# Gated RG-LRU and pooling block with convolutional feed-forward layer

A Trainium2 kernel in Tile, and a series of changes to it. Each change is traced through the code, then its result is given.

The kernel keeps activations channel-major, 128 channels by 512 positions, and walks a job list `JOBS` whose weight blocks arrive in `ORDER`, eight to a chunk. Each chunk and each activation is split into a high and a low F32R part, and `mm` adds three products of these parts in PSUM. TensorE multiplies, VectorE evacuates, scans, pools and convolves, ScalarE evaluates the activation functions, and GpSimd sums squares for the first two norms. Slots come from the rotating tags `T` (59), `W` (6), `raw`, `hi`, `lo` (4 each) and `ps` (8). Tile's tracked dependencies order all of it, and `keep_in_program_order` fixes the sequence of chosen instructions.

## The reference

~~~python
import jax, jax.numpy as jnp
from jax import lax
import numpy as np
D_MODEL = 1024
BATCH = 1
SEQ = 512
DEPTH = 1
LRU_WIDTH = D_MODEL * 5 // 4
LRU_HEADS = 10
LRU_HEAD_DIM = LRU_WIDTH // LRU_HEADS
LRU_C = 8.0
LRU_CONV = 4
POOL_WIDTH = D_MODEL
POOL_WINDOWS = (2, 4, 8, 16)
POOL_GROUPS = len(POOL_WINDOWS)
POOL_GROUP_DIM = POOL_WIDTH // POOL_GROUPS
N_BRANCHES = 2
IN_WIDTH = LRU_WIDTH + POOL_WIDTH + N_BRANCHES * D_MODEL
D_FF = D_MODEL * 11 // 4
FFN_CONV = 3
RMS_EPS = 1e-6
kernel_name = "hybrid_rglru_pool_gated_merge_block"
def rms_norm(x, g):
    x32 = x.astype(jnp.float32)
    y = x32 * lax.rsqrt(jnp.mean(x32 * x32, axis=-1, keepdims=True) + RMS_EPS)
    return (y * g.astype(jnp.float32)).astype(x.dtype)
def depthwise_conv(x, w, b, left):
    k_width = w.shape[0]
    s = x.shape[1]
    xp = jnp.pad(x, ((0, 0), (left, k_width - 1 - left), (0, 0)))
    y = b
    for k in range(k_width):
        y = y + w[k] * xp[:, k:k + s]
    return y
def block_diag(x, w, b):
    bsz, s, _ = x.shape
    h, i, j = w.shape
    y = jnp.einsum('bshi,hij->bshj', x.reshape(bsz, s, h, i), w)
    return y.reshape(bsz, s, h * j) + b
def _lin_combine(left, right):
    a_l, b_l = left
    a_r, b_r = right
    return a_l * a_r, a_r * b_l + b_r
def rglru_direction(xc, wa, ba, wx, bx, lam, reverse):
    x32 = xc.astype(jnp.float32)
    r = jax.nn.sigmoid(block_diag(xc, wa, ba).astype(jnp.float32))
    i = jax.nn.sigmoid(block_diag(xc, wx, bx).astype(jnp.float32))
    log_a = -LRU_C * r * jax.nn.softplus(-lam.astype(jnp.float32))
    a = jnp.exp(log_a)
    b_in = jnp.sqrt(-jnp.expm1(2.0 * log_a)) * (i * x32)
    _, h = lax.associative_scan(_lin_combine, (a, b_in), axis=1, reverse=reverse)
    return h
def multiscale_pool(u):
    bsz, s, width = u.shape
    u32 = u.astype(jnp.float32)
    csum = jnp.concatenate([jnp.zeros((bsz, 1, width), jnp.float32),
                            jnp.cumsum(u32, axis=1)], axis=1)
    t = jnp.arange(s)
    outs = []
    for g, w in enumerate(POOL_WINDOWS):
        sl = slice(g * POOL_GROUP_DIM, (g + 1) * POOL_GROUP_DIM)
        cg = csum[..., sl]
        lo = jnp.clip(t - w // 2, 0, s - 1)
        hi = jnp.clip(t + w // 2 - 1, 0, s - 1)
        win_sum = jnp.take(cg, hi + 1, axis=1) - jnp.take(cg, lo, axis=1)
        count = (hi - lo + 1).astype(jnp.float32)[None, :, None]
        outs.append(win_sum / count - u32[..., sl])
    return jnp.concatenate(outs, axis=-1).astype(u.dtype)
def setup_inputs(seed: int = 0) -> dict:
    key = jax.random.key(seed)
    ks = jax.random.split(key, 32)
    f32 = jnp.float32
    L = DEPTH
    def nrm(k, shape, scale):
        return jax.random.normal(k, shape, f32) * scale
    def gain(k, shape):
        return 1.0 + 0.05 * jax.random.normal(k, shape, f32)
    def lru_lambda(k):
        u = jax.random.uniform(k, (L, LRU_WIDTH), f32, 0.9, 0.999)
        s = u ** (1.0 / LRU_C)
        return jnp.log(s) - jnp.log1p(-s)
    return {
        "x": jax.random.normal(ks[0], (BATCH, SEQ, D_MODEL), f32),
        "g_mix": gain(ks[1], (L, D_MODEL)),
        "w_in": nrm(ks[2], (L, D_MODEL, IN_WIDTH), D_MODEL ** -0.5),
        "b_gate": nrm(ks[3], (L, N_BRANCHES * D_MODEL), 0.01),
        "conv_a_w": nrm(ks[4], (L, LRU_CONV, LRU_WIDTH), LRU_CONV ** -0.5),
        "conv_a_b": nrm(ks[5], (L, LRU_WIDTH), 0.01),
        "wa_f": nrm(ks[6], (L, LRU_HEADS, LRU_HEAD_DIM, LRU_HEAD_DIM), LRU_HEAD_DIM ** -0.5),
        "ba_f": nrm(ks[7], (L, LRU_WIDTH), 0.01),
        "wx_f": nrm(ks[8], (L, LRU_HEADS, LRU_HEAD_DIM, LRU_HEAD_DIM), LRU_HEAD_DIM ** -0.5),
        "bx_f": nrm(ks[9], (L, LRU_WIDTH), 0.01),
        "lam_f": lru_lambda(ks[10]),
        "wa_b": nrm(ks[11], (L, LRU_HEADS, LRU_HEAD_DIM, LRU_HEAD_DIM), LRU_HEAD_DIM ** -0.5),
        "ba_b": nrm(ks[12], (L, LRU_WIDTH), 0.01),
        "wx_b": nrm(ks[13], (L, LRU_HEADS, LRU_HEAD_DIM, LRU_HEAD_DIM), LRU_HEAD_DIM ** -0.5),
        "bx_b": nrm(ks[14], (L, LRU_WIDTH), 0.01),
        "lam_b": lru_lambda(ks[15]),
        "w_pool": nrm(ks[16], (L, POOL_GROUPS, POOL_GROUP_DIM, POOL_GROUP_DIM), POOL_GROUP_DIM ** -0.5),
        "b_pool": nrm(ks[17], (L, POOL_WIDTH), 0.01),
        "pool_scale": gain(ks[18], (L, POOL_WIDTH)),
        "p_a": nrm(ks[19], (L, LRU_WIDTH, D_MODEL), LRU_WIDTH ** -0.5),
        "p_b": nrm(ks[20], (L, POOL_WIDTH, D_MODEL), POOL_WIDTH ** -0.5),
        "w_out": nrm(ks[21], (L, D_MODEL, D_MODEL), D_MODEL ** -0.5),
        "g_ffn": gain(ks[22], (L, D_MODEL)),
        "w_up": nrm(ks[23], (L, D_MODEL, 2 * D_FF), D_MODEL ** -0.5),
        "conv_f_w": nrm(ks[24], (L, FFN_CONV, 2 * D_FF), FFN_CONV ** -0.5),
        "conv_f_b": nrm(ks[25], (L, 2 * D_FF), 0.01),
        "w_down": nrm(ks[26], (L, D_FF, D_MODEL), D_FF ** -0.5),
        "g_final": gain(ks[27], (D_MODEL,)),
    }
def reference(x, g_mix, w_in, b_gate, conv_a_w, conv_a_b, wa_f, ba_f, wx_f, bx_f, lam_f,
              wa_b, ba_b, wx_b, bx_b, lam_b, w_pool, b_pool, pool_scale, p_a, p_b, w_out,
              g_ffn, w_up, conv_f_w, conv_f_b, w_down, g_final):
    for l in range(DEPTH):
        h = rms_norm(x, g_mix[l])
        proj = h @ w_in[l]
        u_a = proj[..., :LRU_WIDTH]
        u_b = proj[..., LRU_WIDTH:LRU_WIDTH + POOL_WIDTH]
        gate_logits = proj[..., LRU_WIDTH + POOL_WIDTH:] + b_gate[l]
        xa = depthwise_conv(u_a, conv_a_w[l], conv_a_b[l], LRU_CONV // 2)
        h_fwd = rglru_direction(xa, wa_f[l], ba_f[l], wx_f[l], bx_f[l], lam_f[l], False)
        h_bwd = rglru_direction(xa, wa_b[l], ba_b[l], wx_b[l], bx_b[l], lam_b[l], True)
        y_a = (h_fwd + h_bwd).astype(x.dtype) @ p_a[l]
        pooled = multiscale_pool(u_b)
        y_b = (block_diag(pooled, w_pool[l], b_pool[l]) * pool_scale[l]) @ p_b[l]
        gates = jax.nn.sigmoid(gate_logits.astype(jnp.float32)).astype(x.dtype)
        merged = gates[..., :D_MODEL] * y_a + gates[..., D_MODEL:] * y_b
        x = x + merged @ w_out[l]
        h = rms_norm(x, g_ffn[l])
        up = depthwise_conv(h @ w_up[l], conv_f_w[l], conv_f_b[l], FFN_CONV // 2)
        act = jax.nn.gelu(up[..., :D_FF], approximate=True) * up[..., D_FF:]
        x = x + act @ w_down[l]
    return rms_norm(x, g_final)
_drawn_inputs = setup_inputs
def setup_inputs(seed=0):
    import zlib
    import numpy as np
    out = dict(_drawn_inputs(seed))
    spreads = {}
    factors = {'b_gate': 24.698,
     'ba_f': 64.0,
     'bx_f': 51.981,
     'ba_b': 64.0,
     'bx_b': 53.661,
     'b_pool': 8.0,
     'conv_f_b': 7.939}
    for name, (base, spread) in spreads.items():
        noise = np.random.default_rng([zlib.crc32(name.encode()), seed]).standard_normal(out[name].shape)
        drawn = base * np.exp(spread * noise) if base else spread * noise
        out[name] = __import__('jax').numpy.asarray(drawn.astype(out[name].dtype))
    for name, factor in factors.items():
        out[name] = (out[name] * factor).astype(out[name].dtype)
    return out
~~~

## The kernel

This version passes the check below.

~~~python
from contextlib import ExitStack
import numpy as np
import concourse.bass as bass
import concourse.tile as tile
from concourse import mybir
from concourse._compat import with_exitstack
F32 = mybir.dt.float32
F32R = mybir.dt.float32r
AF = mybir.ActivationFunctionType
ALU = mybir.AluOpType
P = 128
S = 512
D = 1024
KD = D // P
NH = 10
NF = 22
NF1 = 11
EPS = 1e-6
WINDOWS = (2, 4, 8, 16)
UNITS = 8
NST = 7
TAIL = 256
SLOT = 0.65
CONV_LEAD = 20.0
HEAD_GAP = 8.0
LRU_LAG = 15.0
LRU_GAP = 9.0
POOL_LEAD = 12.0
HEAD_AT = [48.0, 80.0, 112.0, 144.0, 176.0]
M_UB = 10
M_GA = 18
M_GB = 26
COLS = {}
_n = 0
for _name, _w in (
    ("g_mix", 8), ("b_gate", 16), ("conv_a_w", 40), ("conv_a_b", 10),
    ("ba_f", 10), ("bx_f", 10), ("ba_b", 10), ("bx_b", 10), ("lam_f", 10), ("lam_b", 10),
    ("b_pool", 8), ("pool_scale", 8), ("g_ffn", 8), ("conv_f_w", 132), ("conv_f_b", 44),
    ("g_final", 8), ("edge", 26),
):
    COLS[_name] = _n
    _n += _w
NCOLS = _n
def make_jobs():
    jobs = [("start",)]
    fill = [("proj", M) for M in range(NST, M_UB)]
    ub = [("proj", M_UB + m) for m in range(8)]
    gb = [("proj", M_GB + m) for m in range(8)]
    pb = [("pb", m) for m in range(8)]
    pool = [("pool", g) for g in range(4)]
    fill += ub[:4] + pool[:1] + ub[4:6] + pool[1:2] + ub[6:] + pool[2:3] + gb[:1] + pool[3:] + gb[1:2]
    for m in range(8):
        fill += pb[m : m + 1] + gb[m + 2 : m + 3]
    fill += [("proj", M_GA + m) for m in range(8)]
    side = []
    for j in range(0, NH, 2):
        t = HEAD_AT[j // 2]
        side += [(t - CONV_LEAD, 2, ("conv", j)), (t - CONV_LEAD + 5.0, 2, ("conv", j + 1))]
        side += [(t, 1, ("head", j)), (t + HEAD_GAP, 1, ("head", j + 1))]
        side += [(t + HEAD_GAP + LRU_LAG, 0, ("lru", j))]
        side += [(t + HEAD_GAP + LRU_LAG + LRU_GAP, 0, ("lru", j + 1))]
    clock = 0.0
    starts = {}
    for f in fill:
        starts[f] = clock
        clock += 4.0 * SLOT if f[0] == "pool" else 8.0 * SLOT
    side += [(starts["pool", g] - POOL_LEAD, 3, ("plsplit", g)) for g in range(4)]
    side.sort()
    for f in fill:
        while side and side[0][0] <= starts[f]:
            jobs.append(side.pop(0)[2])
        jobs.append(f)
    jobs += [x[2] for x in side]
    jobs += [("pa",), ("wout",), ("up2",)]
    for c in range(2, NF):
        jobs.append(("up", c))
        if c == NF1 + 1:
            jobs += [("down1", m) for m in range(8)]
    jobs += [("down2a",)] + [("down2", m) for m in range(2, 6)] + [("down2z",)]
    return jobs
def job_units(job):
    n = job[0]
    if n == "start":
        return [("w_in", k, m) for k in range(KD) for m in range(NST)]
    if n in ("conv", "plsplit", "lru"):
        return []
    if n == "proj":
        return [("w_in", k, job[1]) for k in range(KD)]
    if n == "head":
        return [(w, job[1]) for w in ("wa_f", "wx_f", "wa_b", "wx_b")]
    if n == "pool":
        return [("w_pool", job[1], k, m) for m in range(2) for k in range(2)]
    if n == "pb":
        return [("p_b", k, job[1]) for k in range(KD)]
    if n == "pa":
        return [("p_a", k, m) for k in range(6) for m in range(8)] + [
            ("p_a", k, m) for m in range(8) for k in range(6, NH)
        ]
    if n == "wout":
        return [("w_out", k, m) for k in range(4) for m in range(8)] + [
            ("w_out", k, m) for m in range(8) for k in range(4, 8)
        ]
    if n == "up2":
        return [("w_up", k, m) for k in range(KD) for m in (0, NF, 1, NF + 1)]
    if n == "up":
        return [("w_up", k, m) for m in (job[1], NF + job[1]) for k in range(KD)]
    if n == "down1":
        return [("w_down", k, job[1]) for k in range(NF1)]
    if n == "down2a":
        return [("w_down", k, m) for k in range(NF1, NF) for m in (0, 1)]
    if n == "down2":
        return [("w_down", k, job[1]) for k in range(NF1, NF)]
    if n == "down2z":
        return [("w_down", k, m) for m in (6, 7) for k in range(NF1, NF)]
    raise ValueError(n)
JOBS = make_jobs()
ORDER = [u for j in JOBS for u in job_units(j)]
POS = {u: i for i, u in enumerate(ORDER)}
NCHUNK = len(ORDER) // UNITS
assert len(ORDER) == NCHUNK * UNITS and len(POS) == len(ORDER)
@with_exitstack
def block_kernel(ctx: ExitStack, tc: tile.TileContext, xT, wts, cst, outT):
    nc = tc.nc
    cp = ctx.enter_context(tc.tile_pool(name="cp", bufs=1))
    wp = ctx.enter_context(tc.tile_pool(name="wp", bufs=1))
    up = ctx.enter_context(tc.tile_pool(name="up", bufs=1))
    lp = ctx.enter_context(tc.tile_pool(name="lp", bufs=1))
    pp = ctx.enter_context(tc.tile_pool(name="pp", bufs=1))
    psp = ctx.enter_context(tc.tile_pool(name="psp", bufs=8, space=bass.MemoryType.PSUM))
    seq = [0]
    def T(dt=F32, name="t"):
        seq[0] += 1
        return up.tile([P, S], dt, tag="T", name=f"{name}_{seq[0]}", bufs=59)
    def W(name="w"):
        seq[0] += 1
        return lp.tile([P, 2, S], F32, tag="W", name=f"{name}_{seq[0]}", bufs=6)
    def PS(name="ps"):
        seq[0] += 1
        return psp.tile([P, S], F32, tag="ps", name=f"{name}_{seq[0]}", bufs=8)
    consts = cp.tile([P, NCOLS], F32, name="consts")
    ones = cp.tile([P, P], F32, name="ones")
    rstd1 = cp.tile([P, S], F32, tag="rstd", name="rstd1", bufs=1)
    eps = cp.tile([P, 1], F32, name="eps")
    warm = cp.tile([P, S], mybir.dt.bfloat16, name="warm")
    def col(name, i):
        c = COLS[name] + i
        return consts[:, c : c + 1]
    nc.vector.memset(warm, 0.0)
    nc.vector.memset(eps, EPS)
    tblw = cp.tile([P, 1], F32, name="tblw")
    nc.scalar.activation(tblw, eps, AF.Exp)
    nc.gpsimd.memset(ones, 1.0)
    raws, his, los = {}, {}, {}
    pinned = [True]
    class Pinned:
        def __getattr__(self, name):
            return lambda *a, **k: pin(getattr(nc.vector, name)(*a, **k))
    ve = Pinned()
    def pin(ins):
        if pinned[0]:
            tc.keep_in_program_order(ins)
    def fetch(c):
        raws[c] = wp.tile([P, UNITS * P], F32, tag="raw", name=f"raw_{c}", bufs=4)
        n = UNITS * P // (2 if c == 0 else 1)
        for s in range(0, UNITS * P, n):
            nc.sync.dma_start(raws[c][:, s : s + n], wts[c][:, s : s + n])
    def cut(c):
        raw = raws.pop(c)
        hi = wp.tile([P, UNITS * P], F32R, tag="hi", name=f"hi_{c}", bufs=4)
        lo = wp.tile([P, UNITS * P], F32R, tag="lo", name=f"lo_{c}", bufs=4)
        n = UNITS * P // (2 if c == 0 else 1)
        for i in range(0, UNITS * P, n):
            s = slice(i, i + n)
            pin(nc.scalar.activation(hi[:, s], raw[:, s], AF.Copy))
            pin(nc.vector.tensor_tensor(lo[:, s], raw[:, s], hi[:, s], op=ALU.subtract))
        his[c], los[c] = hi, lo
    AHEAD = 3
    fetched, ready = [0], [0]
    def need(c, ahead=AHEAD):
        while fetched[0] < min(NCHUNK, c + 1 + ahead):
            fetch(fetched[0])
            fetched[0] += 1
        while ready[0] < min(NCHUNK, c + 1 + ahead):
            cut(ready[0])
            ready[0] += 1
    def unit(u):
        c, i = divmod(POS[u], UNITS)
        need(c, AHEAD if c >= NST else 0)
        s = slice(i * P, (i + 1) * P)
        return his[c][:, s], los[c][:, s]
    def mm(ps, u, x, start, stop, cols=slice(0, S)):
        wh, wl = unit(u)
        xh, xl = x[0][:, cols], x[1][:, cols]
        o = ps[:, cols]
        nc.tensor.matmul(o, wh, xh, start=start, stop=False)
        nc.tensor.matmul(o, wh, xl, start=False, stop=False)
        nc.tensor.matmul(o, wl, xh, start=False, stop=stop)
    def split(t, name, g=None):
        hi, lo = T(F32R, name + "h"), T(F32R, name + "l")
        if g is None:
            pin(nc.scalar.activation(hi, t, AF.Copy))
            pin(nc.vector.tensor_tensor(lo, t, hi, op=ALU.subtract))
        else:
            pin(nc.scalar.activation(hi, t, AF.Copy, scale=g))
            pin(nc.vector.scalar_tensor_tensor(
                lo, in0=t, scalar=g, in1=hi.bitcast(F32), op0=ALU.mult, op1=ALU.subtract
            ))
        return hi, lo
    def row_rstd(ssq, rstd):
        ps = PS("ssq")
        nc.tensor.matmul(ps, ones, ssq, start=True, stop=True)
        std = T(F32, "std")
        nc.scalar.activation(std, ps, AF.Sqrt, scale=1.0 / D, bias=eps)
        nc.vector.reciprocal(rstd, std)
    nc.sync.dma_start(consts, cst)
    wps = PS("warm")
    for _ in range(10):
        nc.tensor.matmul(wps, warm[:, 0:P], warm, start=True, stop=True)
    c4 = cp.tile([P, 20], F32, name="c4")
    c8n = cp.tile([P, 20], F32, name="c8n")
    bps = cp.tile([P, 8], F32, name="bps")
    hbg = cp.tile([P, 16], F32, name="hbg")
    hbx = cp.tile([P, 20], F32, name="hbx")
    def derived():
        for dst, n, w in ((hbg, "b_gate", 16), (hbx[:, 0:NH], "bx_f", NH), (hbx[:, NH:], "bx_b", NH)):
            c = COLS[n]
            ve.tensor_scalar(dst, consts[:, c : c + w], 0.5, None, op0=ALU.mult)
        lam = consts[:, COLS["lam_f"] : COLS["lam_f"] + 20]
        tmp = [cp.tile([P, 20], F32, name=f"tmp{i}") for i in range(5)]
        ab, ee, zz, z2, acc = tmp
        ve.tensor_scalar(ab, lam, -1.0, None, op0=ALU.mult)
        ve.tensor_tensor(ab, ab, lam, op=ALU.max)
        pin(nc.scalar.activation(ee, ab, AF.Exp, scale=-1.0))
        ve.tensor_scalar(zz, ee, 2.0, None, op0=ALU.add)
        ve.reciprocal(zz, zz)
        ve.tensor_tensor(zz, zz, ee, op=ALU.mult)
        ve.tensor_tensor(z2, zz, zz, op=ALU.mult)
        ve.memset(acc, 1.0 / 17.0)
        for n in (15, 13, 11, 9, 7, 5, 3, 1):
            ve.tensor_tensor(acc, acc, z2, op=ALU.mult)
            ve.tensor_scalar(acc, acc, 1.0 / n, None, op0=ALU.add)
        ve.tensor_tensor(acc, acc, zz, op=ALU.mult)
        ve.tensor_scalar(ab, lam, -1.0, 0.0, op0=ALU.mult, op1=ALU.max)
        ve.scalar_tensor_tensor(acc, in0=acc, scalar=2.0, in1=ab, op0=ALU.mult, op1=ALU.add)
        ve.tensor_scalar(c4, acc, 4.0, None, op0=ALU.mult)
        ve.tensor_scalar(c8n, acc, -8.0, None, op0=ALU.mult)
        ve.tensor_tensor(
            bps, consts[:, COLS["b_pool"] : COLS["b_pool"] + 8],
            consts[:, COLS["pool_scale"] : COLS["pool_scale"] + 8], op=ALU.mult,
        )
    xs = []
    banks = [PS(f"st{m}") for m in range(NST)]
    xts = []
    for k in range(KD):
        xt = T(F32, "xt")
        nc.sync.dma_start(xt, xT[k])
        xts.append(xt)
        if k < 4:
            fetch(k)
    fetched[0] = 4
    ssq = T(F32, "ssq")
    def square(k):
        sq = ssq if k == 0 else T(F32, "sq")
        pin(nc.scalar.activation(sq, xts[k], AF.Square))
        if k:
            nc.gpsimd.tensor_tensor(ssq, ssq, sq, op=ALU.add)
    for k in range(KD):
        xs.append(split(xts[k], "x", col("g_mix", k)))
        if k < 4:
            need(k, 0)
        if k == 3:
            derived()
        if k > 1:
            square(k - 2)
    square(KD - 2)
    square(KD - 1)
    for k in range(KD):
        need(min(k, NST - 1), 0)
        for m in range(NST):
            mm(banks[m], ("w_in", k, m), xs[k], k == 0, k == KD - 1)
        if k == KD - 2:
            row_rstd(ssq, rstd1)
    pinned[0] = False
    def evac(ps, name):
        t = T(F32, name)
        nc.vector.tensor_tensor(t, ps, rstd1, op=ALU.mult)
        return t
    def conv(dst, src, names, i, nt, left, ntap):
        wn, bn = names
        nc.scalar.activation(dst, src, AF.Identity, scale=col(wn, left * nt + i), bias=col(bn, i))
        for k in range(ntap):
            o = k - left
            if o == 0:
                continue
            a, b = max(0, -o), S - max(0, o)
            nc.vector.scalar_tensor_tensor(
                dst[:, a:b], in0=src[:, a + o : b + o], scalar=col(wn, k * nt + i),
                in1=dst[:, a:b], op0=ALU.mult, op1=ALU.add,
            )
    ua = [evac(banks[m], f"ua{m}") for m in range(NST)]
    hsum = [None] * NH
    xas, pend = {}, {}
    def head_conv(j):
        xa = T(F32, f"xa{j}")
        conv(xa, ua[j], ("conv_a_w", "conv_a_b"), j, NH, 2, 4)
        xas[j] = xa, split(xa, f"xa{j}")
    def head(j):
        xa, x = xas.pop(j)
        r, i, s = W("r"), W("i"), W("s")
        for d, dn in enumerate("fb"):
            ps = PS(f"hr{j}{dn}")
            mm(ps, ("wa_" + dn, j), x, True, True)
            nc.scalar.activation(r[:, d, :], ps, AF.Sigmoid, bias=col("ba_" + dn, j))
            ps = PS(f"hi{j}{dn}")
            mm(ps, ("wx_" + dn, j), x, True, True)
            c = slice(d * NH + j, d * NH + j + 1)
            nc.scalar.activation(i[:, d, :], ps, AF.Tanh, bias=hbx[:, c], scale=0.5)
        for d in range(2):
            c = slice(d * NH + j, d * NH + j + 1)
            nc.scalar.activation(s[:, d, :], r[:, d, :], AF.Tanh, scale=c4[:, c])
        pend[j] = xa, r, i, s
        if j % 2:
            for h in (j - 1, j):
                r = pend[h][1]
                for d in range(2):
                    c = slice(d * NH + h, d * NH + h + 1)
                    tc.keep_in_program_order(
                        nc.scalar.activation(r[:, d, :], r[:, d, :], AF.Exp, scale=c8n[:, c])
                    )
            for h in (j - 1, j):
                s = pend[h][3]
                tc.keep_in_program_order(nc.scalar.activation(s, s, AF.Sqrt, scale=0.25))
            tc.keep_in_program_order(nc.scalar.activation(tblw, s[:, 0, 0:1], AF.Sigmoid))
    def lru(j):
        xa, r, i, s = pend.pop(j)
        for d in range(2):
            nc.vector.scalar_tensor_tensor(
                i[:, d, :], in0=i[:, d, :], scalar=1.0, in1=xa, op0=ALU.add, op1=ALU.mult
            )
        nc.vector.scalar_tensor_tensor(s, in0=r, scalar=1.0, in1=s, op0=ALU.add, op1=ALU.mult)
        nc.vector.tensor_tensor(s, s, i, op=ALU.mult)
        nc.vector.tensor_tensor_scan(
            i[:, 0, :], r[:, 0, :], s[:, 0, :], 0.0, op0=ALU.mult, op1=ALU.add
        )
        def rev(t):
            a = t[:, 1, :]
            return bass.AP(a.tensor, a.offset + S - 1, [a.ap[0], [-1, S]])
        nc.vector.tensor_tensor_scan(rev(i), rev(r), rev(s), 0.0, op0=ALU.mult, op1=ALU.add)
        h = T(F32, f"h{j}")
        nc.vector.tensor_tensor(h, i[:, 0, :], i[:, 1, :], op=ALU.add)
        hsum[j] = h
    PAD = 16
    PW = S + 2 * PAD
    ubuf = [pp.tile([P, PW], F32, name=f"ub{n}") for n in range(3)]
    wbuf = [pp.tile([P, PW], F32, name=f"wb{n}") for n in range(2)]
    for t in ubuf:
        nc.gpsimd.memset(t[:, 0:PAD], 0.0)
        nc.gpsimd.memset(t[:, PAD + S : PW], 0.0)
    pooled = [None] * 8
    def window(m, ps):
        w = WINDOWS[m // 2]
        u = ubuf[m % 3]
        nc.vector.tensor_tensor(u[:, PAD : PAD + S], ps, rstd1, op=ALU.mult)
        src, n, step = u, 0, 1
        lo, hi = PAD - 8, PAD + S + 8
        nc.vector.tensor_tensor(
            wbuf[0][:, lo:hi], u[:, lo - 1 : hi - 1], u[:, lo:hi], op=ALU.add
        )
        cur, n, sh = wbuf[0], 2, 1
        while n < w:
            lo, hi = lo + sh, hi - sh
            nxt = wbuf[1] if cur is wbuf[0] else wbuf[0]
            nc.vector.tensor_tensor(
                nxt[:, lo:hi], cur[:, lo - sh : hi - sh], cur[:, lo + sh : hi + sh], op=ALU.add
            )
            cur, n, sh = nxt, n * 2, sh * 2
        e0 = COLS["edge"] + sum(v - 1 for v in WINDOWS[: m // 2])
        h = w // 2
        nc.vector.tensor_tensor(
            cur[:, PAD : PAD + h], cur[:, PAD : PAD + h], consts[:, e0 : e0 + h], op=ALU.mult
        )
        if h > 1:
            nc.vector.tensor_tensor(
                cur[:, PAD + S - h + 1 : PAD + S], cur[:, PAD + S - h + 1 : PAD + S],
                consts[:, e0 + h : e0 + 2 * h - 1], op=ALU.mult,
            )
        p = T(F32, f"pooled{m}")
        nc.vector.scalar_tensor_tensor(
            p, in0=cur[:, PAD : PAD + S], scalar=1.0 / w, in1=u[:, PAD : PAD + S],
            op0=ALU.mult, op1=ALU.subtract,
        )
        pooled[m] = p
    gates = [None] * 16
    hs = [None] * NH
    pls = {}
    po = [None] * 8
    yb = [None] * 8
    def run(job):
        n = job[0]
        if n == "proj":
            M = job[1]
            ps = PS(f"proj{M}")
            for k in range(KD):
                mm(ps, ("w_in", k, M), xs[k], k == 0, k == KD - 1)
            if M < M_UB:
                ua.append(evac(ps, f"ua{M}"))
            elif M < M_GA:
                window(M - M_UB, ps)
            else:
                g = evac(ps, f"g{M}")
                c = M - M_GA
                nc.scalar.activation(g, g, AF.Tanh, bias=hbg[:, c : c + 1], scale=0.5)
                gates[M - M_GA] = g
                if M < M_GB and M - M_GA < 4:
                    k = M - M_GA
                    hs[k] = split(hsum[k], f"h{k}")
        elif n == "conv":
            head_conv(job[1])
        elif n == "head":
            head(job[1])
        elif n == "lru":
            lru(job[1])
        elif n == "plsplit":
            g = job[1]
            for k in range(2):
                pls[g, k] = split(pooled[2 * g + k], "pl")
        elif n == "pool":
            g = job[1]
            x = [pls.pop((g, k)) for k in range(2)]
            for m in range(2):
                c = 2 * g + m
                ps = PS("pool")
                for k in range(2):
                    mm(ps, ("w_pool", g, k, m), x[k], k == 0, k == 1)
                t = T(F32, "po")
                nc.scalar.activation(
                    t, ps, AF.Identity, scale=col("pool_scale", c), bias=bps[:, c : c + 1]
                )
                po[c] = split(t, "po")
        elif n == "pb":
            m = job[1]
            ps = PS("pb")
            for k in range(KD):
                mm(ps, ("p_b", k, m), po[k], k == 0, k == KD - 1)
            t = gates[8 + m]
            nc.vector.scalar_tensor_tensor(
                t, in0=t, scalar=1.0, in1=ps, op0=ALU.add, op1=ALU.mult
            )
            yb[m] = t
    def mixed(name, xsrc, kouter, ktot, done):
        bk = [PS(f"{name}{m}") for m in range(8)]
        for k in range(kouter):
            for m in range(8):
                mm(bk[m], (name, k, m), xsrc(k), k == 0, False)
        for m in range(8):
            for k in range(kouter, ktot):
                mm(bk[m], (name, k, m), xsrc(k), False, k == ktot - 1)
            done(m, bk[m])
    for job in JOBS[1:]:
        if job[0] == "pa":
            break
        run(job)
    merged = [None] * 8
    def hsrc(k):
        for i in range(min(k + 3, NH)):
            if hs[i] is None:
                hs[i] = split(hsum[i], f"h{i}")
        return hs[k]
    def merge(m, ps):
        t = gates[m]
        nc.vector.scalar_tensor_tensor(t, in0=t, scalar=1.0, in1=ps, op0=ALU.add, op1=ALU.mult)
        nc.vector.tensor_tensor(t, t, yb[m], op=ALU.add)
        merged[m] = split(t, f"mg{m}", 0.5)
    mixed("p_a", hsrc, 6, NH, merge)
    x1 = [None] * 8
    x1g = [None] * 8
    ssq2 = T(F32, "ssq2")
    rstd2 = cp.tile([P, S], F32, tag="rstd", name="rstd2", bufs=1)
    def resid(m, ps):
        xr = T(F32, "xr")
        nc.sync.dma_start(xr, xT[m])
        nc.vector.tensor_tensor(xr, xr, ps, op=ALU.add)
        x1[m] = xr
        x1g[m] = split(xr, f"x1g{m}", col("g_ffn", m))
        sq = ssq2 if m == 0 else T(F32, "sq")
        nc.scalar.activation(sq, xr, AF.Square)
        if m:
            nc.gpsimd.tensor_tensor(ssq2, ssq2, sq, op=ALU.add)
    mixed("w_out", lambda k: merged[k], 4, KD, resid)
    act = [None] * NF
    def ffn(c, psg, psv):
        u, v = W("fu"), W("fv")
        for n, ps in enumerate((psg, psv)):
            nc.vector.tensor_tensor(u[:, n, :], ps, rstd2, op=ALU.mult)
            conv(v[:, n, :], u[:, n, :], ("conv_f_w", "conv_f_b"), n * NF + c, 2 * NF, 1, 3)
        nc.scalar.activation(v[:, 0, :], v[:, 0, :], AF.Gelu_apprx_tanh)
        t = T(F32, "act")
        nc.vector.tensor_tensor(t, v[:, 0, :], v[:, 1, :], op=ALU.mult)
        act[c] = split(t, f"act{c}")
    bk = [PS("up2") for _ in range(4)]
    for k in range(KD):
        for n, m in enumerate((0, NF, 1, NF + 1)):
            mm(bk[n], ("w_up", k, m), x1g[k], k == 0, k == KD - 1)
    for c in range(2, NF):
        pair = []
        for m in (c, NF + c):
            ps = PS("up")
            for k in range(KD):
                mm(ps, ("w_up", k, m), x1g[k], k == 0, k == KD - 1)
            pair.append(ps)
            if m == 2:
                row_rstd(ssq2, rstd2)
                ffn(0, bk[0], bk[1])
                ffn(1, bk[2], bk[3])
        ffn(c, *pair)
        if c == NF1 + 1:
            for m in range(8):
                ps = PS("dn")
                for k in range(NF1):
                    mm(ps, ("w_down", k, m), act[k], k == 0, k == NF1 - 1)
                nc.vector.tensor_tensor(x1[m], x1[m], ps, op=ALU.add)
    tc.keep_in_program_order(nc.scalar.activation(tblw, eps, AF.Sqrt))
    ssq3 = T(F32, "ssq3")
    rstd3 = cp.tile([P, S], F32, tag="rstd", name="rstd3", bufs=1)
    std3 = T(F32, "std3")
    def final(m, ps, cols=slice(0, S), between=None):
        ve.tensor_tensor(x1[m][:, cols], x1[m][:, cols], ps[:, cols], op=ALU.add)
        sq = ssq3 if m == 0 else T(F32, "sq")
        nc.scalar.activation(sq[:, cols], x1[m][:, cols], AF.Square)
        if between:
            between()
        if m:
            ve.tensor_tensor(ssq3[:, cols], ssq3[:, cols], sq[:, cols], op=ALU.add)
    bk = [PS("dn") for _ in range(2)]
    for k in range(NF1, NF):
        for m in range(2):
            mm(bk[m], ("w_down", k, m), act[k], k == NF1, k == NF - 1)
    for m in range(2):
        final(m, bk[m])
    for m in range(2, 6):
        ps = PS("dn")
        for k in range(NF1, NF):
            mm(ps, ("w_down", k, m), act[k], k == NF1, k == NF - 1)
        final(m, ps)
    def finish(cols, between=None):
        ps = PS("ssq3")
        nc.tensor.matmul(ps[:, cols], ones, ssq3[:, cols], start=True, stop=True)
        nc.scalar.activation(std3[:, cols], ps[:, cols], AF.Sqrt, scale=1.0 / D, bias=eps)
        if between:
            between()
        ve.reciprocal(rstd3[:, cols], std3[:, cols])
    def store(cols, ms):
        for m in ms:
            y = T(F32, "y")
            ve.scalar_tensor_tensor(
                y[:, cols], in0=x1[m][:, cols], scalar=col("g_final", m), in1=rstd3[:, cols],
                op0=ALU.mult, op1=ALU.mult,
            )
            (nc.sync if m % 2 else nc.scalar).dma_start(outT[m][:, cols], y[:, cols])
    pinned[0] = True
    lefts, rights = slice(0, TAIL), slice(TAIL, S)
    for cols in (lefts, rights):
        for m in (6, 7):
            ps = PS("dnz")
            for k in range(NF1, NF):
                mm(ps, ("w_down", k, m), act[k], k == NF1, k == NF - 1, cols)
                if cols is rights and m == 6 and k == NF1 + 4:
                    finish(lefts)
            if cols is rights and m == 7:
                final(m, ps, cols, lambda: store(lefts, (5, 6)))
            else:
                final(m, ps, cols)
            if cols is rights and m == 6:
                store(lefts, range(5))
    finish(rights, lambda: store(lefts, (7,)))
    store(rights, range(8))
def kernel(
    x, g_mix, w_in, b_gate, conv_a_w, conv_a_b, wa_f, ba_f, wx_f, bx_f, lam_f,
    wa_b, ba_b, wx_b, bx_b, lam_b, w_pool, b_pool, pool_scale, p_a, p_b, w_out,
    g_ffn, w_up, conv_f_w, conv_f_b, w_down, g_final,
):
    import concourse.bacc as _bacc
    import concourse.tile as _tile
    from concourse.bass_utils import run_bass_kernel_spmd as _run
    mats = {
        "w_in": w_in[0], "p_a": p_a[0], "p_b": p_b[0], "w_out": w_out[0],
        "w_up": w_up[0], "w_down": w_down[0],
    }
    heads = {"wa_f": wa_f[0], "wx_f": wx_f[0], "wa_b": wa_b[0], "wx_b": wx_b[0]}
    mats = {n: np.asarray(a) for n, a in mats.items()}
    heads = {n: np.asarray(a) for n, a in heads.items()}
    pool = np.asarray(w_pool[0])
    def block(u):
        if u[0] in heads:
            return heads[u[0]][u[1]]
        if u[0] == "w_pool":
            _, g, k, m = u
            return pool[g, k * P : (k + 1) * P, m * P : (m + 1) * P]
        n, k, m = u
        return mats[n][k * P : (k + 1) * P, m * P : (m + 1) * P]
    wts = np.stack(
        [
            np.concatenate([block(u) for u in ORDER[c * UNITS : (c + 1) * UNITS]], axis=1)
            for c in range(NCHUNK)
        ]
    )
    vecs = {
        "g_mix": g_mix, "b_gate": b_gate, "conv_a_w": conv_a_w, "conv_a_b": conv_a_b,
        "ba_f": ba_f, "bx_f": bx_f, "ba_b": ba_b, "bx_b": bx_b, "lam_f": lam_f, "lam_b": lam_b,
        "b_pool": b_pool, "pool_scale": pool_scale, "g_ffn": g_ffn, "conv_f_w": conv_f_w,
        "conv_f_b": conv_f_b, "g_final": g_final,
    }
    parts = [np.asarray(vecs[n]).reshape(-1, P).T for n in COLS if n != "edge"]
    edge = []
    for w in WINDOWS:
        h = w // 2
        edge += [w / (t + h) for t in range(h)]
        edge += [w / (S - t + h) for t in range(S - h + 1, S)]
    parts.append(np.broadcast_to(np.array(edge, np.float32), (P, len(edge))))
    cst = np.ascontiguousarray(np.concatenate(parts, axis=1))
    xT = np.ascontiguousarray(np.asarray(x)[0].T).reshape(KD, P, S)
    nc = _bacc.Bacc("TRN2", target_bir_lowering=False, num_devices=1)
    arrays = {"xT": xT, "wts": wts, "cst": cst}
    args = [
        nc.dram_tensor(n, a.shape, mybir.dt.from_np(a.dtype), kind="ExternalInput").ap()
        for n, a in arrays.items()
    ]
    args.append(nc.dram_tensor("outT", (KD, P, S), F32, kind="ExternalOutput").ap())
    with _tile.TileContext(nc) as tc:
        block_kernel(tc, *args)
    r = _run(nc, [arrays], core_ids=[0])
    y = r.results[0]["outT"].reshape(D, S)
    return np.ascontiguousarray(y.T).reshape(1, S, D)
~~~

## The check

Each version is built for the chip and then run in the instruction-level simulator with its race detector on. The run must end, and the outputs must be finite and agree with the reference within bounds. A version can fail by a data race (a PSUM bank conflict among them), a semaphore race, a deadlock, NaN or inf, wrong values, a read of memory that it has not written, or a refusal by the build. The simulator fills memory that was never written with NaN and refuses most reads of bytes that still belong to an earlier tile. Tile gives a tile its slot at its first write; tiles of one tag take their slots in the order in which the code first writes them, while other ready work may be reordered; a deadlock over slots is found when the kernel is built.

## Change 1, to the kernel above

~~~diff
--- before.py
+++ after.py
@@ -21,12 +21,12 @@
 NST = 7
 TAIL = 256
 SLOT = 0.65
-CONV_LEAD = 20.0
-HEAD_GAP = 8.0
-LRU_LAG = 15.0
+CONV_LEAD = 18.0
+HEAD_GAP = 5.0
+LRU_LAG = 12.0
 LRU_GAP = 9.0
 POOL_LEAD = 12.0
-HEAD_AT = [48.0, 80.0, 112.0, 144.0, 176.0]
+HEAD_AT = [56.0, 85.0, 116.0, 149.0, 184.0]
 M_UB = 10
 M_GA = 18
 M_GB = 26
@@ -308,13 +308,10 @@
         xa, x = xas.pop(j)
         r, i, s = W("r"), W("i"), W("s")
         for d, dn in enumerate("fb"):
-            ps = PS(f"hr{j}{dn}")
-            mm(ps, ("wa_" + dn, j), x, True, True)
-            nc.scalar.activation(r[:, d, :], ps, AF.Sigmoid, bias=col("ba_" + dn, j))
-            ps = PS(f"hi{j}{dn}")
-            mm(ps, ("wx_" + dn, j), x, True, True)
-            c = slice(d * NH + j, d * NH + j + 1)
-            nc.scalar.activation(i[:, d, :], ps, AF.Tanh, bias=hbx[:, c], scale=0.5)
+            for dst, w, b in ((r, "wa_", "ba_"), (i, "wx_", "bx_")):
+                ps = PS(f"hd{j}{dn}")
+                mm(ps, (w + dn, j), x, True, True)
+                nc.scalar.activation(dst[:, d, :], ps, AF.Sigmoid, bias=col(b + dn, j))
         for d in range(2):
             c = slice(d * NH + j, d * NH + j + 1)
             nc.scalar.activation(s[:, d, :], r[:, d, :], AF.Tanh, scale=c4[:, c])
@@ -324,19 +321,14 @@
                 r = pend[h][1]
                 for d in range(2):
                     c = slice(d * NH + h, d * NH + h + 1)
-                    tc.keep_in_program_order(
-                        nc.scalar.activation(r[:, d, :], r[:, d, :], AF.Exp, scale=c8n[:, c])
-                    )
+                    nc.scalar.activation(r[:, d, :], r[:, d, :], AF.Exp, scale=c8n[:, c])
             for h in (j - 1, j):
                 s = pend[h][3]
-                tc.keep_in_program_order(nc.scalar.activation(s, s, AF.Sqrt, scale=0.25))
-            tc.keep_in_program_order(nc.scalar.activation(tblw, s[:, 0, 0:1], AF.Sigmoid))
+                nc.scalar.activation(s, s, AF.Sqrt)
     def lru(j):
         xa, r, i, s = pend.pop(j)
         for d in range(2):
-            nc.vector.scalar_tensor_tensor(
-                i[:, d, :], in0=i[:, d, :], scalar=1.0, in1=xa, op0=ALU.add, op1=ALU.mult
-            )
+            nc.vector.tensor_tensor(i[:, d, :], i[:, d, :], xa, op=ALU.mult)
         nc.vector.scalar_tensor_tensor(s, in0=r, scalar=1.0, in1=s, op0=ALU.add, op1=ALU.mult)
         nc.vector.tensor_tensor(s, s, i, op=ALU.mult)
         nc.vector.tensor_tensor_scan(
@@ -408,8 +400,7 @@
                 window(M - M_UB, ps)
             else:
                 g = evac(ps, f"g{M}")
-                c = M - M_GA
-                nc.scalar.activation(g, g, AF.Tanh, bias=hbg[:, c : c + 1], scale=0.5)
+                nc.scalar.activation(g, g, AF.Sigmoid, bias=col("b_gate", M - M_GA))
                 gates[M - M_GA] = g
                 if M < M_GB and M - M_GA < 4:
                     k = M - M_GA
@@ -443,9 +434,7 @@
             for k in range(KD):
                 mm(ps, ("p_b", k, m), po[k], k == 0, k == KD - 1)
             t = gates[8 + m]
-            nc.vector.scalar_tensor_tensor(
-                t, in0=t, scalar=1.0, in1=ps, op0=ALU.add, op1=ALU.mult
-            )
+            nc.vector.tensor_tensor(t, t, ps, op=ALU.mult)
             yb[m] = t
     def mixed(name, xsrc, kouter, ktot, done):
         bk = [PS(f"{name}{m}") for m in range(8)]
@@ -468,9 +457,9 @@
         return hs[k]
     def merge(m, ps):
         t = gates[m]
-        nc.vector.scalar_tensor_tensor(t, in0=t, scalar=1.0, in1=ps, op0=ALU.add, op1=ALU.mult)
+        nc.vector.tensor_tensor(t, t, ps, op=ALU.mult)
         nc.vector.tensor_tensor(t, t, yb[m], op=ALU.add)
-        merged[m] = split(t, f"mg{m}", 0.5)
+        merged[m] = split(t, f"mg{m}")
     mixed("p_a", hsrc, 6, NH, merge)
     x1 = [None] * 8
     x1g = [None] * 8
~~~

The change computes gates and the head's `i` with Sigmoid instead of a half-scaled Tanh, adjusts `lru`, `pb`, `merge` and the `Sqrt` scale, drops the program-order calls in `head`, and retimes the side jobs. Two things are to be checked: whether the constant factors in `s`, `i`, `yb` and `merged` still multiply to the reference's, and whether the `W` and `T` slots recycle under the new `JOBS` order.

`head` now leaves a sigmoid in `i`, so `i * xa` in `lru` carries no factor 2. `s` is the Tanh of `c4 * r`, which is (1-a)/(1+a), and `AF.Sqrt` without `scale=0.25` leaves its root with no factor 0.5. Then `(r + 1) * s` is the root of 1-a², as in the reference. All 16 `gates` hold sigmoids, `pb` and `merge` multiply by them once, and `split(t, f"mg{m}")` has no 0.5. `merged` is the reference's sum.

A pair of heads takes 2 × 3 = 6 `W` tiles, every slot of the tag. `lru(j + 1)` stands 5 + 12 + 9 = 26 after head `j`, and the next pair starts 29 to 35 after it, so the last readers precede the next first writes. `T` is fullest in `conv` 7: `xs` 16, `po` 16, gates 8, `hsum` 5, `ua` 3, heads 5 and 6 holding 4, and 3 new tiles, at most 55 of 59. Without the calls in `head`, the tracked reads and writes of `r` and `s` still place Tanh before Exp and Sqrt.

Verdict: it passes the check.

Result: the version passed the check.

## Change 2, on top of change 1

~~~diff
--- before.py
+++ after.py
@@ -159,18 +159,18 @@
     def pin(ins):
         if pinned[0]:
             tc.keep_in_program_order(ins)
+    def pieces(c):
+        at = (0, 2, 4, 8) if c == 0 else (0, 8)
+        return [slice(a * P, b * P) for a, b in zip(at, at[1:])]
     def fetch(c):
         raws[c] = wp.tile([P, UNITS * P], F32, tag="raw", name=f"raw_{c}", bufs=4)
-        n = UNITS * P // (2 if c == 0 else 1)
-        for s in range(0, UNITS * P, n):
-            nc.sync.dma_start(raws[c][:, s : s + n], wts[c][:, s : s + n])
+        for s in pieces(c):
+            nc.sync.dma_start(raws[c][:, s], wts[c][:, s])
     def cut(c):
         raw = raws.pop(c)
         hi = wp.tile([P, UNITS * P], F32R, tag="hi", name=f"hi_{c}", bufs=4)
         lo = wp.tile([P, UNITS * P], F32R, tag="lo", name=f"lo_{c}", bufs=4)
-        n = UNITS * P // (2 if c == 0 else 1)
-        for i in range(0, UNITS * P, n):
-            s = slice(i, i + n)
+        for s in pieces(c):
             pin(nc.scalar.activation(hi[:, s], raw[:, s], AF.Copy))
             pin(nc.vector.tensor_tensor(lo[:, s], raw[:, s], hi[:, s], op=ALU.subtract))
         his[c], los[c] = hi, lo
@@ -219,12 +219,7 @@
     c4 = cp.tile([P, 20], F32, name="c4")
     c8n = cp.tile([P, 20], F32, name="c8n")
     bps = cp.tile([P, 8], F32, name="bps")
-    hbg = cp.tile([P, 16], F32, name="hbg")
-    hbx = cp.tile([P, 20], F32, name="hbx")
     def derived():
-        for dst, n, w in ((hbg, "b_gate", 16), (hbx[:, 0:NH], "bx_f", NH), (hbx[:, NH:], "bx_b", NH)):
-            c = COLS[n]
-            ve.tensor_scalar(dst, consts[:, c : c + w], 0.5, None, op0=ALU.mult)
         lam = consts[:, COLS["lam_f"] : COLS["lam_f"] + 20]
         tmp = [cp.tile([P, 20], F32, name=f"tmp{i}") for i in range(5)]
         ab, ee, zz, z2, acc = tmp
~~~

The change moves and splits the first weight chunk in three pieces given by `pieces`, and deletes the half-bias tiles `hbg` and `hbx` with the code that fills them. Two things are to be checked: whether the slices from `pieces` cover every column of `raw`, `hi` and `lo` in each chunk, and whether no remaining instruction reads `hbg` or `hbx`.

For chunk 0, `at` is `(0, 2, 4, 8)`, which gives columns 0:256, 256:512 and 512:1024. For every other chunk it gives 0:1024, and `UNITS * P` is 1024. `fetch` and `cut` loop over the same slices, so each column of `raw` is loaded once and each column of `hi` and `lo` is written once. A pinned Copy reads the columns of one DMA, and the subtract after it reads the same columns. `unit` calls `need` before it returns a slice, so all three pieces are traced ahead of any matmul that reads them, and coverage is complete.

In the version it starts from, the head activations take `bias=col(b + dn, j)` and the gates take `bias=col("b_gate", M - M_GA)`, both columns of `consts`. The other derived per-column operands are `c4`, `c8n` and `bps`, which `derived` still fills. The deleted loop wrote only `hbg` and `hbx`, and no remaining line reads either name, so no reader loses its writer.

Verdict: it passes the check.

Result: the version passed the check.

## Change 3, to the kernel above

~~~diff
--- before.py
+++ after.py
@@ -4,6 +4,7 @@
 import concourse.tile as tile
 from concourse import mybir
 from concourse._compat import with_exitstack
+from concourse.masks import make_identity
 F32 = mybir.dt.float32
 F32R = mybir.dt.float32r
 AF = mybir.ActivationFunctionType
@@ -159,18 +160,18 @@
     def pin(ins):
         if pinned[0]:
             tc.keep_in_program_order(ins)
+    def pieces(c):
+        at = (0, 2, 4, 8) if c == 0 else (0, 8)
+        return [slice(a * P, b * P) for a, b in zip(at, at[1:])]
     def fetch(c):
         raws[c] = wp.tile([P, UNITS * P], F32, tag="raw", name=f"raw_{c}", bufs=4)
-        n = UNITS * P // (2 if c == 0 else 1)
-        for s in range(0, UNITS * P, n):
-            nc.sync.dma_start(raws[c][:, s : s + n], wts[c][:, s : s + n])
+        for s in pieces(c):
+            nc.sync.dma_start(raws[c][:, s], wts[c][:, s])
     def cut(c):
         raw = raws.pop(c)
         hi = wp.tile([P, UNITS * P], F32R, tag="hi", name=f"hi_{c}", bufs=4)
         lo = wp.tile([P, UNITS * P], F32R, tag="lo", name=f"lo_{c}", bufs=4)
-        n = UNITS * P // (2 if c == 0 else 1)
-        for i in range(0, UNITS * P, n):
-            s = slice(i, i + n)
+        for s in pieces(c):
             pin(nc.scalar.activation(hi[:, s], raw[:, s], AF.Copy))
             pin(nc.vector.tensor_tensor(lo[:, s], raw[:, s], hi[:, s], op=ALU.subtract))
         his[c], los[c] = hi, lo
@@ -248,6 +249,10 @@
             bps, consts[:, COLS["b_pool"] : COLS["b_pool"] + 8],
             consts[:, COLS["pool_scale"] : COLS["pool_scale"] + 8], op=ALU.mult,
         )
+    onesr = cp.tile([P, P], F32R, name="onesr")
+    ident = cp.tile([P, P], F32, name="ident")
+    make_identity(nc, ident)
+    nc.gpsimd.tensor_copy(onesr, ones)
     xs = []
     banks = [PS(f"st{m}") for m in range(NST)]
     xts = []
@@ -521,16 +526,28 @@
                 nc.vector.tensor_tensor(x1[m], x1[m], ps, op=ALU.add)
     tc.keep_in_program_order(nc.scalar.activation(tblw, eps, AF.Sqrt))
     ssq3 = T(F32, "ssq3")
-    rstd3 = cp.tile([P, S], F32, tag="rstd", name="rstd3", bufs=1)
-    std3 = T(F32, "std3")
-    def final(m, ps, cols=slice(0, S), between=None):
+    row = T(F32, "row")
+    sums = {}
+    x1gf = []
+    def final(m, ps, cols=slice(0, S)):
         ve.tensor_tensor(x1[m][:, cols], x1[m][:, cols], ps[:, cols], op=ALU.add)
         sq = ssq3 if m == 0 else T(F32, "sq")
         nc.scalar.activation(sq[:, cols], x1[m][:, cols], AF.Square)
-        if between:
-            between()
-        if m:
+        if m < 2:
+            x1gf.append(T(F32, "x1gf"))
+            nc.scalar.activation(x1gf[m], x1[m], AF.Copy, scale=col("g_final", m))
+        if 0 < m < 7:
             ve.tensor_tensor(ssq3[:, cols], ssq3[:, cols], sq[:, cols], op=ALU.add)
+        return sq
+    def sums_of(sq, cols, start):
+        c0, c1 = cols.start // P, cols.stop // P
+        if start:
+            sums[c0] = PS("sums")
+        for c in range(c0, c1):
+            nc.tensor.matmul(
+                sums[c0][:, 2 * c : 2 * c + 2], sq[:, c * P : (c + 1) * P], ones[:, 0:2],
+                start=start and c == c0, stop=not start and c == c1 - 1,
+            )
     bk = [PS("dn") for _ in range(2)]
     for k in range(NF1, NF):
         for m in range(2):
@@ -542,21 +559,37 @@
         for k in range(NF1, NF):
             mm(ps, ("w_down", k, m), act[k], k == NF1, k == NF - 1)
         final(m, ps)
-    def finish(cols, between=None):
-        ps = PS("ssq3")
-        nc.tensor.matmul(ps[:, cols], ones, ssq3[:, cols], start=True, stop=True)
-        nc.scalar.activation(std3[:, cols], ps[:, cols], AF.Sqrt, scale=1.0 / D, bias=eps)
-        if between:
-            between()
-        ve.reciprocal(rstd3[:, cols], std3[:, cols])
-    def store(cols, ms):
-        for m in ms:
-            y = T(F32, "y")
-            ve.scalar_tensor_tensor(
-                y[:, cols], in0=x1[m][:, cols], scalar=col("g_final", m), in1=rstd3[:, cols],
-                op0=ALU.mult, op1=ALU.mult,
+    rows = {}
+    def finish(cols):
+        c0, c1 = cols.start // P, cols.stop // P
+        std = cp.tile([P, c1 - c0], F32, name=f"std3_{c0}")
+        rst = cp.tile([P, c1 - c0], F32, name=f"rst3_{c0}")
+        diag = T(F32, "diag")
+        nc.scalar.activation(std, sums[c0][:, 2 * c0 : 2 * c1 : 2], AF.Sqrt, scale=1.0 / D, bias=eps)
+        ve.reciprocal(rst, std)
+        ps = PS("row")
+        for c in range(c0, c1):
+            d = slice(c * P, (c + 1) * P)
+            ve.tensor_scalar(diag[:, d], ident, rst[:, c - c0 : c - c0 + 1], None, op0=ALU.mult)
+            nc.tensor.matmul(ps[:, d], ones, diag[:, d], start=True, stop=True)
+        rows[c0] = ps
+        nc.scalar.activation(row[:, cols], ps[:, cols], AF.Copy)
+    def store(cols):
+        for q, (m, w) in enumerate(((2, 1), (0, 2), (3, 1), (4, 2), (6, 2))):
+            y = W("y")
+            for n in range(w):
+                if m == 0:
+                    nc.gpsimd.tensor_tensor(
+                        y[:, n, cols], x1gf[n][:, cols], row[:, cols], op=ALU.mult
+                    )
+                else:
+                    ve.scalar_tensor_tensor(
+                        y[:, n, cols], in0=x1[m + n][:, cols], scalar=col("g_final", m + n),
+                        in1=rows[cols.start // P][:, cols], op0=ALU.mult, op1=ALU.mult,
+                    )
+            (nc.scalar if q % 2 else nc.sync).dma_start(
+                outT[m : m + w, :, cols].rearrange("m p s -> p m s"), y[:, 0:w, cols]
             )
-            (nc.sync if m % 2 else nc.scalar).dma_start(outT[m][:, cols], y[:, cols])
     pinned[0] = True
     lefts, rights = slice(0, TAIL), slice(TAIL, S)
     for cols in (lefts, rights):
@@ -564,16 +597,19 @@
             ps = PS("dnz")
             for k in range(NF1, NF):
                 mm(ps, ("w_down", k, m), act[k], k == NF1, k == NF - 1, cols)
-                if cols is rights and m == 6 and k == NF1 + 4:
-                    finish(lefts)
-            if cols is rights and m == 7:
-                final(m, ps, cols, lambda: store(lefts, (5, 6)))
-            else:
-                final(m, ps, cols)
+                if m == 7 and k == NF1 + 6:
+                    sums_of(ssq3, cols, True)
+                if cols is rights and m == 6:
+                    if k == NF1 + 4:
+                        sums_of(sq, lefts, False)
+                    if k == NF1 + 8:
+                        finish(lefts)
+            sq = final(m, ps, cols)
             if cols is rights and m == 6:
-                store(lefts, range(5))
-    finish(rights, lambda: store(lefts, (7,)))
-    store(rights, range(8))
+                store(lefts)
+    sums_of(sq, rights, False)
+    finish(rights)
+    store(rights)
 def kernel(
     x, g_mix, w_in, b_gate, conv_a_w, conv_a_b, wa_f, ba_f, wx_f, bx_f, lam_f,
     wa_b, ba_b, wx_b, bx_b, lam_b, w_pool, b_pool, pool_scale, p_a, p_b, w_out,
~~~

The change takes the final norm's sums from narrow matmuls into `sums`, broadcasts the reciprocal through `ident` and `diag`, stores in grouped DMAs partly fed by GpSimd, and cuts the first weight chunk into three pieces. Two things are to be checked: whether each `sums` column accumulates exactly the `ssq3` and last `sq` contributions under its start flags, and whether all SBUF tiles still fit with `ident` and `onesr` added.

`ssq3` holds blocks 0 to 6, because `final` adds only for `0 < m < 7`; block 7 stays in the returned `sq`. For each half, `sums_of(ssq3, cols, True)` is traced after block 6's add and sets `start` only at `c == c0`. The Trainium skill's page "PSUM — Partial Sum Buffer" says such a matmul clears the written bits of its bank, and one without the flag overwrites where bits are clear and adds where they are set. The second column pair is therefore overwritten, and the later call with `sq` adds to both. `finish` reads columns 0, 2 or 4, 6, and the identity times `rst`, summed by `ones`, broadcasts them.

Per partition, `T`, `W`, `wp` and the pooling buffers take 120,832 + 24,576 + 49,152 + 10,880 = 205,440 bytes. With `ident` and `onesr`, `cp` takes 7,136 when every tile is rounded to 32. The total, 212,576, is below the limit of about 212,800. The five groups in `store` cover blocks 0 to 7 once and read only written halves; `pieces` spans all 1,024 columns.

Verdict: it passes the check.

Result: the version passed the check.

## Change 4, on top of change 3

~~~diff
--- before.py
+++ after.py
@@ -209,13 +209,15 @@
         return hi, lo
     def row_rstd(ssq, rstd):
         ps = PS("ssq")
-        nc.tensor.matmul(ps, ones, ssq, start=True, stop=True)
+        hi, lo = split(ssq, "ssq")
+        nc.tensor.matmul(ps, onesr, hi, start=True, stop=False)
+        nc.tensor.matmul(ps, onesr, lo, start=False, stop=True)
         std = T(F32, "std")
         nc.scalar.activation(std, ps, AF.Sqrt, scale=1.0 / D, bias=eps)
         nc.vector.reciprocal(rstd, std)
     nc.sync.dma_start(consts, cst)
     wps = PS("warm")
-    for _ in range(10):
+    for _ in range(9):
         nc.tensor.matmul(wps, warm[:, 0:P], warm, start=True, stop=True)
     c4 = cp.tile([P, 20], F32, name="c4")
     c8n = cp.tile([P, 20], F32, name="c8n")
@@ -528,14 +530,10 @@
     ssq3 = T(F32, "ssq3")
     row = T(F32, "row")
     sums = {}
-    x1gf = []
     def final(m, ps, cols=slice(0, S)):
         ve.tensor_tensor(x1[m][:, cols], x1[m][:, cols], ps[:, cols], op=ALU.add)
         sq = ssq3 if m == 0 else T(F32, "sq")
         nc.scalar.activation(sq[:, cols], x1[m][:, cols], AF.Square)
-        if m < 2:
-            x1gf.append(T(F32, "x1gf"))
-            nc.scalar.activation(x1gf[m], x1[m], AF.Copy, scale=col("g_final", m))
         if 0 < m < 7:
             ve.tensor_tensor(ssq3[:, cols], ssq3[:, cols], sq[:, cols], op=ALU.add)
         return sq
@@ -574,21 +572,22 @@
             nc.tensor.matmul(ps[:, d], ones, diag[:, d], start=True, stop=True)
         rows[c0] = ps
         nc.scalar.activation(row[:, cols], ps[:, cols], AF.Copy)
-    def store(cols):
-        for q, (m, w) in enumerate(((2, 1), (0, 2), (3, 1), (4, 2), (6, 2))):
+    def store(cols, ms):
+        for m in ms:
             y = W("y")
-            for n in range(w):
+            for n in range(2):
                 if m == 0:
-                    nc.gpsimd.tensor_tensor(
-                        y[:, n, cols], x1gf[n][:, cols], row[:, cols], op=ALU.mult
+                    nc.gpsimd.scalar_tensor_tensor(
+                        y[:, n, cols], in0=x1[n][:, cols], scalar=col("g_final", n),
+                        in1=row[:, cols], op0=ALU.mult, op1=ALU.mult,
                     )
                 else:
                     ve.scalar_tensor_tensor(
                         y[:, n, cols], in0=x1[m + n][:, cols], scalar=col("g_final", m + n),
                         in1=rows[cols.start // P][:, cols], op0=ALU.mult, op1=ALU.mult,
                     )
-            (nc.scalar if q % 2 else nc.sync).dma_start(
-                outT[m : m + w, :, cols].rearrange("m p s -> p m s"), y[:, 0:w, cols]
+            (nc.scalar if m % 4 else nc.sync).dma_start(
+                outT[m : m + 2, :, cols].rearrange("m p s -> p m s"), y[:, :, cols]
             )
     pinned[0] = True
     lefts, rights = slice(0, TAIL), slice(TAIL, S)
@@ -606,10 +605,10 @@
                         finish(lefts)
             sq = final(m, ps, cols)
             if cols is rights and m == 6:
-                store(lefts)
+                store(lefts, (0, 2, 4, 6))
     sums_of(sq, rights, False)
     finish(rights)
-    store(rights)
+    store(rights, (0, 2, 4, 6))
 def kernel(
     x, g_mix, w_in, b_gate, conv_a_w, conv_a_b, wa_f, ba_f, wx_f, bx_f, lam_f,
     wa_b, ba_b, wx_b, bx_b, lam_b, w_pool, b_pool, pool_scale, p_a, p_b, w_out,
~~~

The change feeds `row_rstd` a hi/lo split against `onesr`, issues nine warm-up matmuls, replaces `x1gf` by a GpSimd `scalar_tensor_tensor` on `x1`, and stores output blocks in pairs. Two things are to be checked: whether GpSimd accepts `scalar_tensor_tensor` with these operands, and whether `store` writes every block of `outT` once from a `y` whose halves are both filled.

`store(lefts, (0, 2, 4, 6))` is the first call of `store`, and its first `m` is 0. It therefore reaches `nc.gpsimd.scalar_tensor_tensor` at once, with a tensor `x1[n]`, a per-partition scalar `col("g_final", n)` and a second tensor `row`. All three are in SBUF, so GpSimd's lack of a PSUM port is not the obstacle. The instruction is: the Trainium skill's page "VectorE: DVE Perf Modes" treats `scalar_tensor_tensor` as a Vector instruction, and elsewhere this kernel issues it only through `nc.vector` or `ve`. GpSimd has no such form. In the version it starts from, GpSimd receives a plain `tensor_tensor` on pre-scaled data here. The program is rejected while `store` is being traced.

The second place is in order. Each `m` fills `y[:, 0, cols]` and `y[:, 1, cols]` before its DMA, and 0, 2, 4, 6 in steps of two name all eight blocks of `outT` once per half. Nothing is executed, since the engine choice stops the build.

Verdict: the build refuses it.

Result: the version was refused by the build.

~~~text
ValueError: I-5554: Engine Pool is invalid for TensorScalarPtr instruction. Must be DVE. A scalar_tensor_tensor runs only on the Vector engine (DVE), and the compiler refuses the program. Use nc.vector.scalar_tensor_tensor
  line 665, in kernel: block_kernel(tc, *args)
  line 608, in block_kernel: store(lefts, (0, 2, 4, 6))
  line 580, in store: nc.gpsimd.scalar_tensor_tensor(
~~~

## Change 5, to the kernel above

~~~diff
--- before.py
+++ after.py
@@ -468,9 +468,9 @@
         return hs[k]
     def merge(m, ps):
         t = gates[m]
-        nc.vector.scalar_tensor_tensor(t, in0=t, scalar=1.0, in1=ps, op0=ALU.add, op1=ALU.mult)
+        nc.vector.tensor_tensor(t, t, ps, op=ALU.mult)
         nc.vector.tensor_tensor(t, t, yb[m], op=ALU.add)
-        merged[m] = split(t, f"mg{m}", 0.5)
+        merged[m] = split(t, f"mg{m}")
     mixed("p_a", hsrc, 6, NH, merge)
     x1 = [None] * 8
     x1g = [None] * 8
~~~

The change makes `merge` multiply `gates[m]` directly by the PSUM result and split the sum into `merged[m]` without the 0.5 scale. Two things are to be checked: whether the value that `run` leaves in `gates[m]` is the factor that a plain product requires, and whether `yb[m]` has the scale that an unscaled `merged[m]` requires.

`run` stores `AF.Tanh` of 0.5·g plus `hbg` in `gates`, and `derived` makes `hbg` half of `b_gate`. With σ the reference's sigmoid, `gates[m]` therefore holds 2σ-1. A plain product with the `p_a` result gives (2σ_a-1)·y_a, where the reference has σ_a·y_a. The `scalar=1.0` that turned 2σ-1 into 2σ has left `merge`, and nothing in `run` supplies it.

`yb[m]` still comes from `pb` as `(t + 1) * ps`, which is 2σ_b·y_b. An unscaled `split` needs σ_b·y_b, because the 0.5 that halved both terms is gone. `merged[m]` becomes (2σ_a-1)·y_a + 2σ_b·y_b. With both gates at 0.5, the first branch vanishes instead of entering at half weight, and the second enters at full weight instead of half.

All eight blocks pass through `w_out` into `x1`, where the unscaled `xT` is added, so the later norms cannot remove the error. Every tile is written and ordered as before; the output's values are wrong.

Verdict: it gives wrong values.

Result: the version gave wrong values.

~~~text
output 0 (1, 512, 1024): relative error 5.218e-01 (under 2e-2 is asked for); farthest at (0, 261, 561): -0.27403438091278076 for -3.2077672481536865
~~~

## Change 6, on top of change 3

~~~diff
--- before.py
+++ after.py
@@ -209,13 +209,15 @@
         return hi, lo
     def row_rstd(ssq, rstd):
         ps = PS("ssq")
-        nc.tensor.matmul(ps, ones, ssq, start=True, stop=True)
+        hi, lo = split(ssq, "ssq")
+        nc.tensor.matmul(ps, onesr, hi, start=True, stop=False)
+        nc.tensor.matmul(ps, onesr, lo, start=False, stop=True)
         std = T(F32, "std")
         nc.scalar.activation(std, ps, AF.Sqrt, scale=1.0 / D, bias=eps)
         nc.vector.reciprocal(rstd, std)
     nc.sync.dma_start(consts, cst)
     wps = PS("warm")
-    for _ in range(10):
+    for _ in range(9):
         nc.tensor.matmul(wps, warm[:, 0:P], warm, start=True, stop=True)
     c4 = cp.tile([P, 20], F32, name="c4")
     c8n = cp.tile([P, 20], F32, name="c8n")
~~~

The change makes `row_rstd` split its sum of squares into hi and lo parts and accumulate two F32R matmuls against `onesr`, and issues nine warm-up matmuls instead of ten. Two things are to be checked: whether the two matmuls add up the whole of `ssq` in one PSUM group, and whether the pinned `split` in the first call can run without waiting on later pinned work or `T` slots.

`split` writes `hi` as the F32R copy of `ssq` and `lo` as `ssq` minus `hi`, so together they carry the sum. The matmul on `hi` has `start=True` and overwrites the 512 columns of one `ps` bank; the matmul on `lo` has `start=False` and adds to the same columns. `onesr` is copied from `ones` before either call of `row_rstd`. The bank thus receives the column sums of all of `ssq`, and `std` reads it after both matmuls.

The first call comes at `k == KD - 2`, after `need(6, 0)` has traced the last start chunk's `cut`. The pinned instructions ahead of this `split` are earlier splits, squares and cuts and the work of `derived`, and none of them reads `rstd1`. `T` has by then been asked for 8 `xt`, 16 split tiles, `ssq`, 7 `sq`, these 2 and `std`: 35 of 59, so no slot need be reused. The ninth `ps` tile takes the bank of `wps`, which the nine warm-up matmuls leave without a reader. In the second call `pinned[0]` is False.

Verdict: it passes the check.

Result: the version passed the check.

## Change 7, to the kernel above

~~~diff
--- before.py
+++ after.py
@@ -408,8 +408,7 @@
                 window(M - M_UB, ps)
             else:
                 g = evac(ps, f"g{M}")
-                c = M - M_GA
-                nc.scalar.activation(g, g, AF.Tanh, bias=hbg[:, c : c + 1], scale=0.5)
+                nc.scalar.activation(g, g, AF.Sigmoid, bias=col("b_gate", M - M_GA))
                 gates[M - M_GA] = g
                 if M < M_GB and M - M_GA < 4:
                     k = M - M_GA
~~~

The change computes the merge gates with a Sigmoid biased by the `b_gate` column, in place of a half-scaled Tanh biased by `hbg`. Two things are to be checked: whether the arithmetic that `pb` and `merge` apply to `gates` and the 0.5 in `merged` suit the value now stored there, and whether `col("b_gate", M - M_GA)` selects the bias for that gate block.

`AF.Sigmoid` on the evacuated logits plus bias leaves σ itself in `gates`. `pb` still computes `(t + 1) * ps`, so `yb[m]` is (1+σ_b)·y_b. `merge` likewise computes (1+σ_a)·y_a, adds `yb[m]`, and `split` scales the sum by 0.5. Adding one and halving turns a half-angle Tanh into σ, but it turns σ into 0.5·(1+σ). `merged[m]` is therefore 0.5·(1+σ_a)·y_a + 0.5·(1+σ_b)·y_b. Each branch is too large by 0.5·(1-σ) times its value; a closed gate passes half of its branch, and a gate at 0.5 passes three quarters.

The bias is the right one. `b_gate` has 16 columns in `consts`, and `M - M_GA` runs from 0 to 15 as `M` runs from 18 to 33, eight blocks for each branch. `scale` is left at one, which fits the full bias.

The excess varies with position and channel, enters `x1` through `w_out` and is not removed by a later norm. All reads are ordered and written; only the values are wrong.

Verdict: it gives wrong values.

Result: the version gave wrong values.

~~~text
output 0 (1, 512, 1024): relative error 2.559e-01 (under 2e-2 is asked for); farthest at (0, 200, 811): 1.0422049760818481 for -0.3449185788631439
~~~
